# A change to a kernel

A Trainium2 kernel in raw Bass. Each change is traced through the code before it is run; then its result is given, and at the end why.

## The inputs

From the reference program:

~~~python
D_MODEL = 1024
BATCH = 1
SEQ = 256
DEPTH = 2
CHUNK = 64
Q_BLOCK = 128
HEAD_DIM = 64
FOX_HEADS = 12
FOX_WIDTH = FOX_HEADS * HEAD_DIM
DIFF_HEADS = 6
DIFF_QK_WIDTH = DIFF_HEADS * 2 * HEAD_DIM
DIFF_V_DIM = 2 * HEAD_DIM
DIFF_V_WIDTH = DIFF_HEADS * DIFF_V_DIM
MEM_HEADS = 4
MEM_WIDTH = MEM_HEADS * HEAD_DIM
MEM_TOKENS = 256
MIX_WIDTH = FOX_WIDTH + MEM_WIDTH
ROPE_THETA = 500000.0
ROT_DIM = HEAD_DIM // 4
D_FF = 256 * ((8 * D_MODEL // 3 + 255) // 256)
N_EXPERTS = 8
TOP_K = 2
EXPERT_FF = 7 * D_MODEL // 2
N_A = DEPTH // 2
N_B = DEPTH - N_A
N_DENSE = (DEPTH + 1) // 2
N_MOE = DEPTH // 2
EPS = 1e-5
MAX_START = 4096
kernel_name = "yoco_fox_diffattn_mem_moe_trunk"
_drawn_inputs = setup_inputs
def setup_inputs(seed: int = 0) -> dict:
    key = jax.random.key(seed)
    ks = jax.random.split(key, 26)
    f32 = jnp.float32
    def w(k, shape, fan_in):
        return jax.random.normal(k, shape, f32) * (fan_in ** -0.5)
    def gain(k, shape):
        return 1.0 + 0.02 * jax.random.normal(k, shape, f32)
    start = jax.random.randint(ks[2], (BATCH, 1), 0, MAX_START, dtype=jnp.int32)
    positions = start + jnp.arange(SEQ, dtype=jnp.int32)[None, :]
    a_cols = 3 * FOX_WIDTH + FOX_HEADS + MEM_WIDTH
    return {
        "x": jax.random.normal(ks[0], (BATCH, SEQ, D_MODEL), f32),
        "mem": jax.random.normal(ks[1], (BATCH, MEM_TOKENS, D_MODEL), f32),
        "positions": positions,
        "mix_norm_g": gain(ks[3], (DEPTH, D_MODEL)),
        "ffn_norm_g": gain(ks[4], (DEPTH, D_MODEL)),
        "mem_norm_g": gain(ks[5], (DEPTH, D_MODEL)),
        "w_mem_kv": w(ks[6], (DEPTH, D_MODEL, 2 * MEM_WIDTH), D_MODEL),
        "w_out": w(ks[7], (DEPTH, MIX_WIDTH, D_MODEL), MIX_WIDTH),
        "w_in_a": w(ks[8], (N_A, D_MODEL, a_cols), D_MODEL),
        "b_forget": 0.1 * jax.random.normal(ks[9], (N_A, FOX_HEADS), f32),
        "w_q_b": w(ks[10], (N_B, D_MODEL, DIFF_QK_WIDTH + MEM_WIDTH), D_MODEL),
        "lambda_q1": 0.1 * jax.random.normal(ks[11], (N_B, HEAD_DIM), f32),
        "lambda_k1": 0.1 * jax.random.normal(ks[12], (N_B, HEAD_DIM), f32),
        "lambda_q2": 0.1 * jax.random.normal(ks[13], (N_B, HEAD_DIM), f32),
        "lambda_k2": 0.1 * jax.random.normal(ks[14], (N_B, HEAD_DIM), f32),
        "subln_g": gain(ks[15], (N_B, DIFF_V_DIM)),
        "kv_norm_g": gain(ks[16], (D_MODEL,)),
        "w_kv_shared": w(ks[17], (D_MODEL, DIFF_QK_WIDTH + DIFF_V_WIDTH), D_MODEL),
        "w_gate_up_dense": w(ks[18], (N_DENSE, D_MODEL, 2 * D_FF), D_MODEL),
        "w_down_dense": w(ks[19], (N_DENSE, D_FF, D_MODEL), D_FF),
        "w_router": w(ks[20], (N_MOE, D_MODEL, N_EXPERTS), D_MODEL),
        "w_gate_up_moe": w(ks[21], (N_MOE, N_EXPERTS, D_MODEL, 2 * EXPERT_FF), D_MODEL),
        "w_down_moe": w(ks[22], (N_MOE, N_EXPERTS, EXPERT_FF, D_MODEL), EXPERT_FF),
        "final_norm_g": gain(ks[23], (D_MODEL,)),
    }
def setup_inputs(seed=0):
    import zlib
    import numpy as np
    out = dict(_drawn_inputs(seed))
    spreads = {}
    factors = {'mem_norm_g': 5.764,
     'subln_g': 18.918,
     'kv_norm_g': 2.936,
     'final_norm_g': 8.448,
     'ffn_norm_g': 3.191}
    for name, (base, spread) in spreads.items():
        noise = np.random.default_rng([zlib.crc32(name.encode()), seed]).standard_normal(out[name].shape)
        drawn = base * np.exp(spread * noise) if base else spread * noise
        out[name] = __import__('jax').numpy.asarray(drawn.astype(out[name].dtype))
    for name, factor in factors.items():
        out[name] = (out[name] * factor).astype(out[name].dtype)
    return out
~~~

## The kernel

This version passes the check below. Parts that the changes do not touch are left out, as marked.

~~~python
import math
from contextlib import ExitStack
import concourse.bass as bass
from concourse import mybir
import numpy as np
P = 128
F32, F32R, BF16 = mybir.dt.float32, mybir.dt.float32r, mybir.dt.bfloat16
I32, U32 = mybir.dt.int32, mybir.dt.uint32
ALU, ACT, AX = mybir.AluOpType, mybir.ActivationFunctionType, mybir.AxisListType
D, SEQ, MEM = 1024, 256, 256
KC = D // P
NT = SEQ // P
HD = 64
FOX_H, DIFF_H, MEM_H = 12, 6, 4
FOX_W, MEM_W = FOX_H * HD, MEM_H * HD
DV = 2 * HD
D_FF, N_EXP, E_FF = 2816, 8, 3584
# ... lines 18 to 20 left out
EPS = 1e-5
# ... lines 22 to 27 left out
WIDE = 256
# ... lines 29 to 39 left out
U_MOE = U_KV + (P_END - P_KV)
MOE_STEPS = E_FF // 512
MOE_UNITS = 6 * MOE_STEPS
# ... lines 43 to 74 left out
def norm_count(n, t):
    return 2 * [0, 1, 3, 4, 6, 7].index(n) + t + 1
# ... lines 77 to 99 left out
def moe_pos(kind, j, a):
    if kind == "D":
        return (8 + 6 * j if j < MOE_STEPS - 1 else MOE_UNITS - 2) + a
# ... lines 103 to 108 left out
def tb_count(ps, use, final=False):
    if ps:
        return TB_USES.index(use) + 1 - 2 * (final and (use == "T6" or use[:4] == "back"))
    if use[:4] == "back":
        return TB0 + int(use[4])
    if use == "oneT":
        return TB_USES0.index("gather0") + 1
    return TB_USES0.index(use) + 1 - (final and use == "T6")
def tb_bank(ps, use):
# ... lines 118 to 124 stand in the diff
def build(nc, x, mem, positions, mix_norm_g, ffn_norm_g, mem_norm_g, w_mem_kv, w_out, w_in_a, b_forget, w_q_b,
          lambda_q1, lambda_k1, lambda_q2, lambda_k2, subln_g, kv_norm_g, w_kv_shared, w_gate_up_dense,
          w_down_dense, w_router, w_gate_up_moe, w_down_moe, final_norm_g, out):
    with ExitStack() as ctx:
        def sb(name, shape, dt=F32):
            return ctx.enter_context(nc.sbuf_tensor(name, shape, dt))
        def sem(name):
            return ctx.enter_context(nc.semaphore(name))
# ... lines 133 to 135 left out
        X = sb("X", [P, NT, D])
        hn = sb("hn", [P, NT, D])
        gain = sb("gain", [P, D])
        op_hi = [sb(f"op_hi{i}", [P, KC, SEQ], F32R) for i in range(2)]
        op_lo = [sb(f"op_lo{i}", [P, KC, SEQ], F32R) for i in range(2)]
        tok = sb("tok", [P, NT, D])
# ... lines 142 to 157 left out
        slot_ohT = sb("slot_ohT", [P, SEQ], F32R)
# ... lines 159 to 163 left out
        ye_hi, ye_lo = op_hi[1][:, :, P:2 * P], op_lo[1][:, :, P:2 * P]
# ... lines 165 to 190 left out
        stat = sb("stat", [P, 8, 4, NT])
# ... lines 192 to 212 left out
        tok_f = sb("tok_f", [P, NT, 2])
        tok_id = sb("tok_id", [P, NT, 2], F32R)
# ... lines 215 to 221 left out
        share = sb("share", [P, 2, NT])
        back_of = sb("back_of", [P, 2, NT], I32)
        over = sb("over", [P, 2])
        over_i = sb("over_i", [P, 1], I32)
        bank = [ctx.enter_context(nc.psum_tensor(f"bank{i}", [P, 512], F32)) for i in range(8)]
# ... lines 227 to 230 left out
        unit_used = sem("unit_used")
# ... lines 232 to 237 left out
        gain_in = sem("gain_in")
# ... lines 239 to 244 left out
        norm_ss, norm_var, norm_std = sem("norm_ss"), sem("norm_var"), sem("norm_std")
# ... lines 246 to 249 left out
        hn_ready = sem("hn_ready")
# ... lines 251 to 275 left out
        x_added = sem("x_added")
        logit_ready, top_ready, gate_exp = sem("logit_ready"), sem("top_ready"), sem("gate_exp")
        member_ready, rank_ready, route_ready = sem("member_ready"), sem("rank_ready"), sem("route_ready")
        oh_ready = sem("oh_ready")
        tb_ready = sem("tb_ready")
        ohT_out = sem("ohT_out")
        xg_hi_ready, xg_lo_ready = sem("xg_hi_ready"), sem("xg_lo_ready")
        ye_hi_ready, ye_lo_ready = sem("ye_hi_ready"), sem("ye_lo_ready")
# ... lines 284 to 292 stand in the diff
            return w.rearrange("(k p) n -> p k n", p=P)
        mem_kv_v = [rows(w_mem_kv[i]) for i in range(2)]
        in_a_v, q_b_v, kv_v = rows(w_in_a[0]), rows(w_q_b[0]), rows(w_kv_shared)
        out_v = [rows(w_out[i]) for i in range(2)]
# ... lines 297 to 319 left out
        def head_cols(p):
            what, i = PROJ[p]
            c = WIDE * (i % 2) + 2 * WIDE * (what == "qd")
            return hn[:, :, c:c + WIDE]
        def y1(buf, c):
            if c >= 6:
# ... lines 326 to 331 stand in the diff
            def load(c, turns, src, shape):
                if is_extra(c):
                    i = EXTRAS.index(c)
                    sp.wait_ge(o_tr, 3)
                    dst, landed = extra_slot[i].rearrange("p (k n) -> p k n", k=shape), extra_in[i]
                else:
                    r = ring(c)
                    if not (isinstance(turns, int) and r + RAW * turns < RAW):
                        sp.wait_ge(lo_ready, unit_at(r - RAW) + RAW * turns + 1)
                    dst, landed = raw[:, r % RAW, :].rearrange("p (k n) -> p k n", k=shape), raw_in[r % RAW]
                sp.dma_start(dst, src).then_inc(landed, 16)
            for t in range(NT):
                sp.dma_start(tok[:, t, :], mem[0, P * t:P * (t + 1), :]).then_inc(mem_in[t], 16)
            for p in range(P_KV):
                load(unit_of(p), 0, proj_source(p), 2 if PROJ[p][0] == "rows" else KC)
                if p == 0:
                    sp.dma_start(X[:], x[0].rearrange("(t p) d -> p t d", p=P)).then_inc(x_in, 16)
# ... lines 349 to 365 left out
            def expert_loads(ps):
                def expert(e, extra=False):
# ... lines 368 to 371 left out
                    def go(kind, j):
                        for a in range(2):
                            c = base + moe_pos(kind, j, a)
                            if kind == "D":
# ... lines 376 to 379 left out
                            if extra == is_extra(c):
                                load(c, turns, src, 2 if kind == "D" else 4)
                    for j in range(MOE_STEPS):
                        go("G", j)
                        go("U", j)
                        if j:
                            go("D", j - 1)
                        if not j and ps == 0 and not extra and isinstance(e, int) and e == 0:
                            expert(N_EXP - 1, extra=True)
                    go("D", MOE_STEPS - 1)
                expert(0)
                with sp.Fori(1, N_EXP - 1) as e:
# ... lines 392 to 405 stand in the diff
                     ffn_norm_g[1], final_norm_g]
            def load_gain(n, applied):
                pool.wait_ge(hn_ready, applied)
                g = gains[n].rearrange("(a d) -> a d", a=1)
                pool.dma_start(gain[:], g.to_broadcast([P, D])).then_inc(gain_in, 16)
# ... lines 411 to 457 left out
            pool.dma_start(gain[:], mem_norm_g[1:2, :].to_broadcast([P, D])).then_inc(mem_gain_in, 16)
# ... lines 459 to 463 left out
            g.iota(slot_no[:], pattern=[[1, SEQ]], base=0, channel_multiplier=0,
                   allow_small_or_imprecise_dtypes=True).then_inc(slots_ready, 1)
            g.iota(tok_f[:], pattern=[[P, NT], [0, 2]], base=0, channel_multiplier=1,
                   allow_small_or_imprecise_dtypes=True).then_inc(slots_ready, 1)
            pool.wait_ge(pv_ready, N0)
            pool.dma_start(mix_gain, mix_norm_g[1:2, :].to_broadcast([P, D])).then_inc(mix_gain_in, 16)
# ... lines 470 to 472 left out
            g.tensor_tensor(hn_lo[:, 0, :], hn[:, 0, :], hn_hi[:, 0, :].bitcast(F32), ALU.subtract).then_inc(hn_lo_ready, 1)
            load_gain(7, 28)
            for t in range(NT):
                pool.dma_start(hn_rows[P * t:P * (t + 1), :], hn[:, t, :]).then_inc(hn_saved, 16)
            pool.wait_ge(hn_saved, 16 * NT)
            for e in range(1, N_EXP):
# ... lines 479 to 481 left out
                pool.wait_ge(y_out, 2 * e)
# ... lines 483 to 494 left out
        def _(act):
            a = nc.scalar
            own = [0]
            def step(ins):
                own[0] += 1
                ins.then_inc(act_step, 1)
                act.wait_ge(act_step, own[0])
# ... lines 502 to 512 left out
            def sqrt_table():
                a.activation(warm[:], warm[:], ACT.Sqrt)
# ... lines 515 to 519 left out
            def norm_squares(n, src, ready):
                if n:
                    act.wait_ge(tr_ready, 4 * n)
                for t in range(NT):
                    act.wait_ge(ready[min(t, len(ready) - 1)], 16)
                    a.activation(hn[:, t, :], src[:, t, :], ACT.Square,
                                 accum_out=stat[:, n, 0, t:t + 1]).then_inc(norm_ss, 1)
# ... lines 527 to 532 left out
            def sum_norm(n, ready, base):
                for q in range(3):
                    sum_squares(q, ready, base)
                norm_sqrt(n, 0)
                sum_squares(3, ready, base)
                norm_sqrt(n, 1)
# ... lines 539 to 616 left out
            def exp1(g):
# ... lines 618 to 622 left out
                a.activation(pr[:, 0:w0], b[:, 0:w0], ACT.Exp, bias=negm[:, S1 + g, 0:1],
                             accum_out=rsum[:, S1 + g, 0:1])
                a.activation(pr[:, w0:w0 + w1], b[:, w0:w0 + w1], ACT.Exp, bias=negm[:, S1 + g, 1:2],
                             accum_out=rsum[:, S1 + g, 1:2]).then_inc(exp_done, 1)
# ... lines 627 to 635 left out
            def head_squares(h):
                act.wait_ge(o_out, h + 1)
                for t in range(NT):
                    i = 4 * (h // 2) + 2 * t + h % 2
                    ins = a.activation(o_sq[:, t, :], tok[:, t, DV * h:DV * (h + 1)], ACT.Square,
                                       accum_out=o_ss[:, 0, i:i + 1])
# ... lines 642 to 660 left out
            def ffn_silu(j, turns=0):
                act.wait_ge(unit_used, U_FFN + ffn_pos("G", j) + 1 + RAW * turns)
# ... lines 663 to 724 left out
            for t in range(NT):
                act.wait_ge(hn_ready, 26 + 2 * t)
                a.copy(hn_hi[:, t, :], hn[:, t, :]).then_inc(hn_hi_ready, 1)
# ... lines 728 to 730 left out
            def experts_act(ps):
                ub = U_MOE + ps * N_EXP * MOE_UNITS
                tb, turn = tb_start(ps), tb_turn(ps)
                hb = FFN_STEPS + MOE_STEPS * N_EXP * ps
                def halves(use, base, dst, done):
                    for i in range(2):
                        act.wait_ge(tb_ready, base + tb_count(ps, f"{use}{i}"))
# ... lines 738 to 745 stand in the diff
                    act.wait_ge(unit_used, ub + MOE_UNITS * e)
                    act.wait_ge(hn_saved, 16 * e + 16 * (NT - 1))
                    for i in range(2):
                        a.copy(ye_rows[:, 512 * i:512 * (i + 1)], bank[i][:]).then_inc(y_out, 1)
                def one_hot_T(e):
                    act.wait_ge(tb_ready, tb + turn * e + tb_count(ps, "oneT"))
                    a.copy(slot_ohT[:], bank[tb_bank(ps, "oneT")][:, 0:SEQ]).then_inc(ohT_out, 1)
                def expert(e, turns, first=False, final=False):
                    unit0 = ub + MOE_UNITS * (e if isinstance(e, int) else 1)
# ... lines 755 to 757 left out
                    def evac_T(j):
                        act.wait_ge(tb_ready, tb + turn * e + tb_count(ps, f"T{j}", final))
                        a.copy(h2T_hi[j % 2][:], bank[tb_bank(ps, f"T{j}")][:]).then_inc(h2_hi, 1)
                    def silu(j):
                        act.wait_ge(unit_used, ub + moe_pos("G", j, 1) + 1 + MOE_UNITS * e)
# ... lines 763 to 775 left out
                    for j in range(1, MOE_STEPS):
# ... lines 777 to 782 left out
                        hi("D", j - 1, 0)
                        silu(j)
                        hi("D", j - 1, 1)
                        if j == 1 and ps:
                            one_hot_T(e)
                    if not final:
# ... lines 789 to 791 left out
                    hi("D", MOE_STEPS - 1, 0)
                    evac_T(MOE_STEPS - 1)
                    hi("D", MOE_STEPS - 1, 1)
                halves("gather", tb - tb_count(ps, "gather1"), xg_hi, xg_hi_ready)
# ... lines 796 to 815 stand in the diff
            own = [0]
            def step(ins):
                own[0] += 1
                ins.then_inc(dve_step, 1)
                dve.wait_ge(dve_step, own[0])
# ... lines 821 to 829 left out
            def norm_mean(n, t, parts=0):
                dve.wait_ge(norm_ss, norm_count(n, t))
                if parts:
                    step(d.tensor_reduce(stat[:, n, 0, t:t + 1], ss_part[:, t, 0:parts], AX.X, ALU.add))
                d.tensor_scalar(stat[:, n, 1, t:t + 1], stat[:, n, 0, t:t + 1], 1.0 / D, EPS, ALU.mult,
                                ALU.add).then_inc(norm_var, 1)
            def norm_scale(n, t):
                dve.wait_ge(norm_std, norm_count(n, t))
                step(d.reciprocal(stat[:, n, 3, t:t + 1], stat[:, n, 2, t:t + 1]))
            def apply_gain(n, src, of, t, h):
# ... lines 840 to 845 left out
                else:
                    dve.wait_ge(gain_in, 16 * (n - 2 if n < 5 else n - 3))
                dst = tok if n == 5 else hn
                cols = slice(512 * h, 512 * (h + 1))
                g = bank[4 + 2 * n + h][:] if n < 2 else mix_gain[:, cols] if n == 5 else gain[:, cols]
                d.scalar_tensor_tensor(out=dst[:, t, cols], in0=src[:, t, cols], scalar=stat[:, of, 3, t:t + 1],
                                       in1=g, op0=ALU.mult, op1=ALU.mult).then_inc(hn_ready, 1)
# ... lines 853 to 861 left out
            def sum_norm(n, banks, ready, counts, done):
                for q in range(4):
                    if q == 3:
                        norm_mean(n, 0, 2)
                    t, cols = q // 2, slice(512 * (q % 2), 512 * (q % 2 + 1))
                    dve.wait_ge(ready[q], counts[q])
                    d.tensor_tensor(X[:, t, cols], X[:, t, cols], bank[banks + q][:], ALU.add).then_inc(done, 1)
                norm_scale(n, 0)
                apply_gain(n, X, n, 0, 0)
                norm_mean(n, 1, 2)
                apply_gain(n, X, n, 0, 1)
                norm_scale(n, 1)
                for h in range(2):
                    apply_gain(n, X, n, 1, h)
# ... lines 876 to 885 left out
            def take(p):
                what, i = PROJ[p]
                dve.wait_ge(unit_used, unit_of(p) + 1)
                b2 = bank[proj_bank(p)][:].rearrange("p (c n) -> p c n", c=2)
                cols = slice(WIDE * i, WIDE * (i + 1))
# ... lines 891 to 1244 left out
            def add_rows(q):
                t, cols = q // 2, slice(512 * (q % 2), 512 * (q % 2 + 1))
# ... lines 1247 to 1276 left out
            d.tensor_tensor(member_bf[:], oh[:, 0], oh[:, 1], ALU.add).then_inc(member_ready, 1)
            d.tensor_tensor(member[:, :, 0:N_EXP], oh[:, 0], oh[:, 1], ALU.add)
            step(d.tensor_tensor(gates[:, :, 0], top[:, :, 1], top[:, :, 0], ALU.subtract))
            d.tensor_tensor(gates[:, :, 0], gates[:, :, 0], stat[:, 6, 3, :], ALU.mult).then_inc(top_ready, 1)
            dve.wait_ge(hn_hi_ready, 2)
            d.tensor_tensor(hn_lo[:, 1, :], hn[:, 1, :], hn_hi[:, 1, :].bitcast(F32), ALU.subtract).then_inc(hn_lo_ready, 1)
# ... lines 1283 to 1285 left out
            def combine_weights():
# ... lines 1287 to 1312 left out
                d.tensor_copy(over_i[:], over[:, 1:2]).then_inc(route_ready, 1)
            def experts_dve(ps):
                ub = U_MOE + ps * N_EXP * MOE_UNITS
# ... lines 1316 to 1318 left out
                ab = 4 + NT * 2 + 4 - (0 if ps else 4 * N_EXP)
                yb = 1 - (0 if ps else N_EXP)
                def one_hot(e):
                    for t in range(NT):
                        ins = d.tensor_scalar(slot_oh[:, t, :], slot_no[:, P * ps:P * (ps + 1)],
                                              rank[:, t, bass.ds(e, 1)], member[:, t, bass.ds(e, 1)],
                                              ALU.is_equal, ALU.mult)
                    ins.then_inc(oh_ready, 1)
                def halves(use, count, hi, lo, ready, done):
                    for i in range(2):
                        dve.wait_ge(ready, count + i + 1)
                        b = bank[tb_bank(ps, f"gather{i}")] if use == "gather" else bank[i]
                        d.tensor_tensor(lo[:, 4 * i:4 * i + 4, :], b[:].rearrange("p (c n) -> p c n", c=4),
                                        hi[:, 4 * i:4 * i + 4, :].bitcast(F32), ALU.subtract).then_inc(done, 1)
                def output_lo(e):
                    halves("output", 2 * (yb + e) - 2, ye_hi, ye_lo, ye_hi_ready, ye_lo_ready)
                def add_back(e, i):
                    t, h = i // 2, i % 2
                    cols = slice(512 * h, 512 * (h + 1))
                    dve.wait_ge(tb_ready, tb + turn * e - turn
                                + tb_count(ps, f"back{i}", isinstance(e, int) and e == N_EXP))
                    dve.wait_ge(x_added, ab + 4 * e - 4)
# ... lines 1341 to 1352 stand in the diff
                        if not (first and ps == 0 and moe_pos(kind, j, k) < 3):
                            split_lo(unit0 + moe_pos(kind, j, k), turns)
                    def evac_T(j):
                        dve.wait_ge(h2_hi, hb + MOE_STEPS * e + j + 1)
                        d.tensor_tensor(h2T_lo[j % 2][:], bank[tb_bank(ps, f"T{j}")][:], h2T_hi[j % 2][:].bitcast(F32),
                                        ALU.subtract).then_inc(h2_lo, 1)
                    def mul(j):
                        dve.wait_ge(unit_used, ub + moe_pos("U", j, 1) + 1 + MOE_UNITS * e)
                        dve.wait_ge(silu_done, hb + MOE_STEPS * e + j + 1)
                        if j >= 2:
                            dve.wait_ge(tb_ready, tb + turn * e + tb_count(ps, f"T{j - 2}"))
                        elif not first:
                            dve.wait_ge(tb_ready, tb + turn * e - turn + tb_count(ps, "T6"))
                        d.tensor_tensor(h2[j % 2][:], gate_act[j % 2][:], bank[3 + 2 * (j % 2)][:],
                                        ALU.mult).then_inc(mul_done, 1)
                    lo("G", 0, 0)
                    lo("G", 0, 1)
                    if ps and not first:
                        output_lo(e)
                    lo("U", 0, 0)
                    lo("U", 0, 1)
                    if ps and not first:
                        add_back(e, 0)
                        add_back(e, 1)
                    lo("G", 1, 0)
                    if ps and not first:
                        add_back(e, 2)
                        add_back(e, 3)
                    mul(0)
                    for j in range(1, MOE_STEPS):
# ... lines 1383 to 1387 left out
                        if j == 5 and ps == 0 and not final:
                            dve.wait_ge(rows_ready, e + 1)
                            d.tensor_copy(row_of[:], bank[2][:, 0:1]).then_inc(rows_out, 1)
                        lo("U", j, 1)
                        if j == 3 and not final:
# ... lines 1393 to 1400 stand in the diff
                    if not final:
                        halves("gather", xb + 2 + 2 * e, xg_hi, xg_lo, xg_hi_ready, xg_lo_ready)
                    lo("D", MOE_STEPS - 1, 0)
                    evac_T(MOE_STEPS - 1)
                    lo("D", MOE_STEPS - 1, 1)
# ... lines 1406 to 1408 left out
                halves("gather", xb, xg_hi, xg_lo, xg_hi_ready, xg_lo_ready)
                if ps == 0:
                    split_lo(U_MOE + 2)
                    combine_weights()
# ... lines 1413 to 1442 stand in the diff
            def product(dst, pairs, start=True, stop=True):
                n = len(pairs)
                for i, ((sh, sl), (mh, ml)) in enumerate(pairs):
                    m.matmul(dst, sh, mh, start=start and i == 0, stop=False)
                    m.matmul(dst, sh, ml, start=False, stop=False)
                    last = m.matmul(dst, sl, mh, start=False, stop=stop and i == n - 1)
                return last
            def norm_transposes(n):
                if n and n != 2:
                    pe.wait_ge(fill_lo, int(FILL[NORM_FILL[n] - 1]))
                for g in range(4):
# ... lines 1454 to 1456 left out
                    pe.wait_ge(hn_ready, 4 * n + g + 1)
                    for c in range(4):
                        k = 4 * h + c
                        last = m.transpose(bank[g][:, P * c:P * (c + 1)], hn[:, t, P * k:P * (k + 1)], ident[:])
                    last.then_inc(tr_ready, 1)
            def project(p, parts=(0, 1)):
# ... lines 1463 to 1480 left out
                for c in parts:
                    dst = b[:, WIDE * c:WIDE * (c + 1)]
                    sl = slice(P * c, P * (c + 1))
                    if what in ("mk", "q", "k", "qm"):
                        last = product(dst, [((wh[:, k, sl], wl[:, k, sl]), (hi[:, k, :], lo[:, k, :]))
                                             for k in range(KC)])
                    else:
                        last = product(dst, [((hi[:, k, sl], lo[:, k, sl]), (wh[:, k, :], wl[:, k, :]))
                                             for k in range(KC)])
                if 1 in parts:
                    last.then_inc(unit_used, 1)
            def out_rows(p, parts=(0, 1)):
                _, i = PROJ[p]
                u = unit_of(p)
                first, final = p in (P_OUT0, P_OUT1), p in (P_M1 - 1, P_END - 1)
# ... lines 1496 to 1509 left out
                for t in parts:
                    sl = slice(P * t, P * (t + 1))
                    for h in range(2):
                        cols = slice(512 * h, 512 * (h + 1))
                        last = product(bank[4 + 2 * t + h][:],
                                       [((y(op_hi, 2 * i + k, sl), y(op_lo, 2 * i + k, sl)),
                                         (wh[:, k, cols], wl[:, k, cols])) for k in range(2)], start=first, stop=final)
                        if final and not (t == 1 and h == 1):
                            last.then_inc(acc_ready, 1)
# ... lines 1519 to 1525 left out
            def small_transposes(dst, n):
                for t in range(NT):
                    last = m.transpose(dst[:, n * t:n * (t + 1)], small_T[0:n, P * t:P * (t + 1)], ident[0:n, 0:n])
# ... lines 1529 to 1571 left out
            def values0_pair(s):
# ... lines 1573 to 1581 left out
                for k in range(2):
                    for i in range(2):
                        rows_i = slice(HD * i, HD * (i + 1))
                        cols = slice(HD * (h + i), HD * (h + i + 1))
# ... lines 1586 to 1742 left out
            def ffn_down(j, it=0, moved=0, first=False, final=False, parts=(0, 1)):
# ... lines 1744 to 1749 left out
                for t in parts:
                    for h in range(2):
                        cols = slice(512 * h, 512 * (h + 1))
                        sls = [slice(WIDE * k + P * t, WIDE * k + P * (t + 1)) for k in range(2)]
                        last = product(bank[2 * t + h][:],
# ... lines 1755 to 1818 left out
            for g in range(4):
                t, h = g // 2, g % 2
                pe.wait_ge(x_out, 5 + g)
                for c in range(4):
                    k = 4 * h + c
                    last = m.transpose(bank[g][:, P * c:P * (c + 1)], X[:, t, P * k:P * (k + 1)], ident[:])
                last.then_inc(tr_ready, 1)
            pe.wait_ge(router_hi, 2)
            hi, lo = op_hi[FILL_BUF[7]], op_lo[FILL_BUF[7]]
            for t in range(NT):
# ... lines 1829 to 1831 left out
                for k in range(KC):
                    m.matmul(b, hi[:, k, sl], router[:, k, :], start=k == 0, stop=False)
                    last = m.matmul(b[:, 0:N_EXP], lo[:, k, sl], router[:, k, 0:N_EXP], start=False, stop=k == KC - 1)
            last.then_inc(logit_ready, 1)
# ... lines 1836 to 1842 left out
            def experts_pe(ps):
                ub = U_MOE + ps * N_EXP * MOE_UNITS
                hb = FFN_STEPS + MOE_STEPS * N_EXP * ps
                xb = 2 * N_EXP * ps
                ab = 4 + NT * 2 + 4 - (0 if ps else 4 * N_EXP)
# ... lines 1848 to 1852 left out
                def gather(waits):
                    for i in range(2):
# ... lines 1855 to 1857 left out
                        for c in range(4):
                            cols = slice(P * (4 * i + c), P * (4 * i + c + 1))
                            for t in range(NT):
                                last = one_pass(b[:, P * c:P * (c + 1)], hn_hi[:, t, cols], hn_lo[:, t, cols],
                                                slot_oh[:, t, :], slot_oh[:, t, :], t == 0, t == NT - 1)
                        last.then_inc(tb_ready, 1)
                def gather_rows(e):
                    for i in range(2):
# ... lines 1866 to 1868 left out
                        for c in range(4):
                            k = 4 * i + c
                            last = m.transpose(b[:, P * c:P * (c + 1)], xg_rows[:, P * k:P * (k + 1)], ident[:])
                        last.then_inc(tb_ready, 1)
                def back(e, parts):
                    if 0 in parts:
                        pe.wait_ge(ye_lo_ready, 2 * (yb + e))
                        pe.wait_ge(ohT_out, yb + e)
                    for i in parts:
                        after_last = isinstance(e, int) and e == N_EXP
                        s, val = [(h2_lo, hb + MOE_STEPS * e - 1) if after_last else (xg_lo_ready, xb + 2 * e + 2),
                                  (h2_lo, hb + MOE_STEPS * e),
                                  (x_added, ab + 4 * e - 3), (x_added, ab + 4 * e - 2)][i]
                        pe.wait_ge(s, val)
                        t, h = i // 2, i % 2
                        oneT = slot_ohT[:, P * t:P * (t + 1)]
                        one_pass(bank[tb_bank(ps, f"back{i}")][:].rearrange("p (c n) -> p c n", c=4), oneT, oneT,
                                 ye_hi[:, 4 * h:4 * h + 4, :], ye_lo[:, 4 * h:4 * h + 4, :], True,
                                 True).then_inc(tb_ready, 1)
                def one_hot_transposes():
                    for t in range(NT):
# ... lines 1890 to 1895 stand in the diff
                        pe.wait_ge(lo_ready, c + MOE_UNITS * e + 1)
                        wh = whi[:, c % SPLIT, :].rearrange("p (k n) -> p k n", k=4)
                        wl = wlo[:, c % SPLIT, :].rearrange("p (k n) -> p k n", k=4)
                        product(bank[2 + 2 * (j % 2) + (kind == "U")][:],
                                [((xg_hi[:, 4 * a + k, :], xg_lo[:, 4 * a + k, :]), (wh[:, k, :], wl[:, k, :]))
                                 for k in range(4)], start=a == 0, stop=a == 1).then_inc(unit_used, 1)
                    def down(j, a):
                        c = ub + moe_pos("D", j, a)
                        pe.wait_ge(h2_lo, hb + MOE_STEPS * e + j + 1)
                        pe.wait_ge(lo_ready, c + MOE_UNITS * e + 1)
                        wh = whi[:, c % SPLIT, :].rearrange("p (k n) -> p k n", k=2)
                        wl = wlo[:, c % SPLIT, :].rearrange("p (k n) -> p k n", k=2)
                        for h in range(2):
                            cols = slice(512 * h, 512 * (h + 1))
                            sls = [slice(P * (2 * a + k), P * (2 * a + k + 1)) for k in range(2)]
                            last = product(bank[h][:],
# ... lines 1912 to 1917 stand in the diff
                        if j == MOE_STEPS - 1 and not ps:
                            pe.wait_ge(*((ohT_out, 1) if final else (xg_lo_ready, xb + 2 * e + 3)))
                        elif not ps:
                            pe.wait_ge(h2_lo, hb + MOE_STEPS * e + max(j - 1, 0))
                        elif j == 0:
                            pe.wait_ge(x_added, ab + 4 * e)
                        elif j == 2:
                            pe.wait_ge(ohT_out, yb + e + 1)
                        elif j == MOE_STEPS - 1 and final:
# ... lines 1927 to 1931 left out
                        for c in range(4):
                            last = m.transpose(bank[tb_bank(ps, f"T{j}")][:, P * c:P * (c + 1)],
                                               h2[j % 2][:, P * c:P * (c + 1)], ident[:])
                        last.then_inc(tb_ready, 1)
                    for j in range(MOE_STEPS):
# ... lines 1937 to 1946 left out
                        if j == 5 and ps == 0 and not final:
                            pe.wait_ge(oh_ready, e + 2)
                            for t in range(NT):
                                last = m.matmul(bank[2][:, 0:2], slot_oh[:, t, :], tok_id[:, t, :], start=t == 0,
                                                stop=t == NT - 1)
                            last.then_inc(rows_ready, 1)
# ... lines 1953 to 1961 left out
                        if j == MOE_STEPS - 1 and not final and ps == 0:
                            gather_rows(e)
                        elif j == MOE_STEPS - 1 and not final:
                            gather([[(oh_ready, ob + e + 2), (h2_lo, hb + MOE_STEPS * e + 5)],
                                    [(h2_lo, hb + MOE_STEPS * e + 6)]])
                        if j == 1 and not ps and not first:
                            pe.wait_ge(y_out, 2 * e)
# ... lines 1969 to 1975 left out
                pe.wait_ge(hn_lo_ready, NT)
                gather([[(oh_ready, ob + 1)], []])
                expert(0, first=True)
# ... lines 1979 to 1988 stand in the diff
        "w_q_b", "lambda_q1", "lambda_k1", "lambda_q2", "lambda_k2", "subln_g", "kv_norm_g", "w_kv_shared",
        "w_gate_up_dense", "w_down_dense", "w_router", "w_gate_up_moe", "w_down_moe", "final_norm_g"]
def kernel(**inputs):
# ... lines 1992 to 2000 left out
    args.append(nc.dram_tensor("out_0_dram", (1, SEQ, D), F32, kind="ExternalOutput").ap())
# ... lines 2002 to 2004 left out
~~~

## The check

Each version is built for the chip and then run in the instruction-level simulator with its race detector on. The run must end, and the outputs must be finite and agree with the reference within bounds. A version can fail by a data race, a semaphore race, a deadlock, NaN or inf, wrong values, a read of memory that it has not written, or a refusal by the build. The simulator fills memory that was never written with NaN and refuses most reads of bytes that still belong to an earlier tile.

## Change 1, to the kernel above

~~~diff
--- before.py
+++ after.py
@@ -118,7 +118,7 @@
     if ps:
         return 6 + tb_count(1, use) % 2
     if use[:4] == "back":
-        return 7 - int(use[4]) % 2
+        return (7, 6, 2, 3)[int(use[4])]
     return 6 if use == "oneT" else 6 + int(use[-1]) % 2
 S1, R1 = N0, N0
 N_SMALL = 8
@@ -284,9 +284,8 @@
         hn_hi_ready, hn_lo_ready = sem("hn_hi_ready"), sem("hn_lo_ready")
         slots_ready = sem("slots_ready")
         hn_saved = sem("hn_saved")
-        y_out, back_in = sem("y_out"), sem("back_in")
+        y_out, back_in, y_half = sem("y_out"), sem("back_in"), sem("y_half")
         rows_ready, rows_out, rows_in = sem("rows_ready"), sem("rows_out"), sem("rows_in")
-        x_final = sem("x_final")
         out_done = sem("out_done")
         act_step, dve_step = sem("act_step"), sem("dve_step")
         def rows(w):
@@ -326,6 +325,9 @@
                 home = (h2T_hi if buf is op_hi else h2T_lo)[0]
                 return home[:, SEQ * (c - 6):SEQ * (c - 5)]
             return buf[KV_BUF][:, c, :]
+        def load_flag(engine):
+            engine.wait_ge(route_ready, 1)
+            return engine.value_load(over_i[0:1, 0:1], min_val=0, max_val=1)
         block = ctx.enter_context(nc.Block())
         @block.sync
         def _(sp):
@@ -392,14 +394,14 @@
                     expert(e)
                 expert(N_EXP - 1)
             expert_loads(0)
-            sp.wait_ge(route_ready, 1)
-            flag = sp.value_load(over_i[0:1, 0:1], min_val=0, max_val=1)
+            flag = load_flag(sp)
             with sp.If(flag == 1):
                 expert_loads(1)
-            for t in range(NT):
-                sp.wait_ge(hn_ready, 30 + 2 * t)
-                sp.dma_start(out[0, P * t:P * (t + 1), :], hn[:, t, :]).then_inc(out_done, 16)
-            sp.wait_ge(out_done, 16 * NT)
+            for g in range(2 * NT):
+                t, cols = g // 2, slice(512 * (g % 2), 512 * (g % 2 + 1))
+                sp.wait_ge(hn_ready, 29 + g)
+                sp.dma_start(out[0, P * t:P * (t + 1), cols], hn[:, t, cols]).then_inc(out_done, 16)
+            sp.wait_ge(out_done, 16 * 2 * NT)
         @block.gpsimd
         def _(pool):
             gains = [mem_norm_g[0], mix_norm_g[0], mem_norm_g[1], ffn_norm_g[0], kv_norm_g, mix_norm_g[1],
@@ -738,8 +740,11 @@
                         a.copy(dst[:, 4 * i:4 * i + 4, :],
                                bank[tb_bank(ps, f"{use}{i}")][:].rearrange("p (c n) -> p c n", c=4)).then_inc(done, 1)
                 def output_hi(e):
-                    act.wait_ge(unit_used, ub + MOE_UNITS * e)
                     for i in range(2):
+                        if ps or i:
+                            act.wait_ge(unit_used, ub + MOE_UNITS * e)
+                        else:
+                            act.wait_ge(y_half, 1)
                         a.copy(ye_hi[:, 4 * i:4 * i + 4, :],
                                bank[i][:].rearrange("p (c n) -> p c n", c=4)).then_inc(ye_hi_ready, 1)
                 def output_rows(e):
@@ -796,20 +801,21 @@
                 expert(0, 0, first=True)
                 with act.Fori(1, N_EXP - 1) as e:
                     expert(e, (MOE_UNITS // RAW) * e - MOE_UNITS // RAW)
+                flag = None if ps else load_flag(act)
                 expert(N_EXP - 1, 0, final=True)
+                if ps:
+                    output_hi(N_EXP)
+                return flag, output_hi
+            flag, output_hi = experts_act(0)
+            with act.If(flag == 1):
                 output_hi(N_EXP)
-            experts_act(0)
-            act.wait_ge(route_ready, 1)
-            flag = act.value_load(over_i[0:1, 0:1], min_val=0, max_val=1)
-            with act.If(flag == 1):
                 experts_act(1)
-            sqrt_table()
-            act.wait_ge(x_final, 1)
-            for t in range(NT):
-                a.activation(hn[:, t, :], X[:, t, :], ACT.Square, accum_out=stat[:, 7, 0, t:t + 1]).then_inc(norm_ss, 1)
-            for t in range(NT):
-                act.wait_ge(norm_var, norm_count(7, t))
-                a.activation(stat[:, 7, 2, t:t + 1], stat[:, 7, 1, t:t + 1], ACT.Sqrt).then_inc(norm_std, 1)
+                sqrt_table()
+                sum_norm(7, x_added, 4 + NT * 2 + 4 * N_EXP)
+            with act.If(flag == 0):
+                sqrt_table()
+                output_hi(N_EXP)
+                sum_norm(7, x_added, 4 + NT * 2)
         @block.vector
         def _(dve):
             d = nc.vector
@@ -1341,12 +1347,11 @@
                     d.scalar_tensor_tensor(out=X[:, t, cols], in0=bank[tb_bank(ps, f"back{i}")][:],
                                            scalar=comb[:, t, bass.ds(e - 1, 1)], in1=X[:, t, cols],
                                            op0=ALU.mult, op1=ALU.add).then_inc(x_added, 1)
-                def add_stored(i):
+                def add_stored(i, t):
                     dve.wait_ge(back_in, 16 * NT * (i + 1))
                     dve.wait_ge(x_added, 4 + NT * i)
-                    for t in range(NT):
-                        d.scalar_tensor_tensor(out=X[:, t, :], in0=hn[:, t, :], scalar=share[:, i, t:t + 1],
-                                               in1=X[:, t, :], op0=ALU.mult, op1=ALU.add).then_inc(x_added, 1)
+                    d.scalar_tensor_tensor(out=X[:, t, :], in0=hn[:, t, :], scalar=share[:, i, t:t + 1],
+                                           in1=X[:, t, :], op0=ALU.mult, op1=ALU.add).then_inc(x_added, 1)
                 def expert(e, turns, first=False, final=False):
                     unit0 = ub + MOE_UNITS * (e if isinstance(e, int) else 1)
                     def lo(kind, j, k):
@@ -1393,8 +1398,8 @@
                             if ps:
                                 dve.wait_ge(tb_ready, tb + turn * e + tb_count(ps, "oneT"))
                             one_hot(e + 1)
-                        if j in (2, 4) and final and not ps:
-                            add_stored(j // 2 - 1)
+                        if 2 <= j <= 5 and final and not ps:
+                            add_stored((j - 2) // NT, (j - 2) % NT)
                         lo("D", j - 1, 0)
                         lo("D", j - 1, 1)
                         mul(j)
@@ -1413,30 +1418,47 @@
                 expert(0, 0, first=True)
                 with dve.Fori(1, N_EXP - 1) as e:
                     expert(e, (MOE_UNITS // RAW) * e - MOE_UNITS // RAW)
+                flag = None if ps else load_flag(dve)
                 expert(N_EXP - 1, 0, final=True)
+                if ps:
+                    output_lo(N_EXP)
+                    for i in range(4):
+                        add_back(N_EXP, i)
+                    dve.wait_ge(x_added, ab + 4 * N_EXP)
+                return flag, output_lo, add_back
+            dve.wait_ge(slots_ready, 2)
+            d.tensor_copy(tok_id[:], tok_f[:])
+            flag, output_lo, add_back = experts_dve(0)
+            def final_gain(t, h):
+                cols = slice(512 * h, 512 * (h + 1))
+                d.scalar_tensor_tensor(out=hn[:, t, cols], in0=X[:, t, cols], scalar=stat[:, 7, 3, t:t + 1],
+                                       in1=gain[:, cols], op0=ALU.mult, op1=ALU.mult).then_inc(hn_ready, 1)
+            steps = own[0]
+            with dve.If(flag == 1):
                 output_lo(N_EXP)
                 for i in range(4):
                     add_back(N_EXP, i)
-                dve.wait_ge(x_added, ab + 4 * N_EXP)
-            dve.wait_ge(slots_ready, 2)
-            d.tensor_copy(tok_id[:], tok_f[:])
-            experts_dve(0)
-            dve.wait_ge(route_ready, 1)
-            flag = dve.value_load(over_i[0:1, 0:1], min_val=0, max_val=1)
-            with dve.If(flag == 1):
+                dve.wait_ge(x_added, 4 + NT * 2 + 4)
                 experts_dve(1)
-            d.memset(over[:, 1:2], 0.0).then_inc(x_final, 1)
-            dve.wait_ge(gain_in, 16 * 4)
-            for t in range(NT):
-                dve.wait_ge(norm_ss, norm_count(7, t))
-                d.tensor_scalar(stat[:, 7, 1, t:t + 1], stat[:, 7, 0, t:t + 1], 1.0 / D, EPS, ALU.mult,
-                                ALU.add).then_inc(norm_var, 1)
-                dve.wait_ge(norm_std, norm_count(7, t))
-                step(d.reciprocal(stat[:, 7, 3, t:t + 1], stat[:, 7, 2, t:t + 1]))
+                for t in range(NT):
+                    norm_mean(7, t, 2)
+                    norm_scale(7, t)
+                    for h in range(2):
+                        final_gain(t, h)
+            own[0] = steps
+            with dve.If(flag == 0):
+                output_lo(N_EXP)
+                for i in range(3):
+                    add_back(N_EXP, i)
+                norm_mean(7, 0, 2)
+                add_back(N_EXP, 3)
+                norm_scale(7, 0)
+                final_gain(0, 0)
+                norm_mean(7, 1, 2)
+                final_gain(0, 1)
+                norm_scale(7, 1)
                 for h in range(2):
-                    cols = slice(512 * h, 512 * (h + 1))
-                    d.scalar_tensor_tensor(out=hn[:, t, cols], in0=X[:, t, cols], scalar=stat[:, 7, 3, t:t + 1],
-                                           in1=gain[:, cols], op0=ALU.mult, op1=ALU.mult).then_inc(hn_ready, 1)
+                    final_gain(1, h)
         @block.tensor
         def _(pe):
             m = nc.tensor
@@ -1890,6 +1912,16 @@
                         last = m.transpose(bank[tb_bank(ps, "oneT")][:, P * t:P * (t + 1)],
                                            slot_oh[:, t, :].bitcast(F32), ident[:])
                     last.then_inc(tb_ready, 1)
+                def back_last():
+                    pe.wait_ge(ohT_out, 1)
+                    for i in range(4):
+                        t, h = i // 2, i % 2
+                        b = bank[tb_bank(0, f"back{i}")][:].rearrange("p (c n) -> p c n", c=4)
+                        oneT = slot_ohT[:, P * t:P * (t + 1)]
+                        pe.wait_ge(ye_hi_ready, h + 1)
+                        m.matmul(b, oneT, ye_hi[:, 4 * h:4 * h + 4, :], start=True, stop=False)
+                        pe.wait_ge(ye_lo_ready, h + 1)
+                        m.matmul(b, oneT, ye_lo[:, 4 * h:4 * h + 4, :], start=False, stop=True).then_inc(tb_ready, 1)
                 def expert(e, first=False, final=False):
                     def up(kind, j, a):
                         c = ub + moe_pos(kind, j, a)
@@ -1912,6 +1944,8 @@
                                            [((h2T_hi[j % 2][:, s], h2T_lo[j % 2][:, s]),
                                              (wh[:, k, cols], wl[:, k, cols])) for k, s in enumerate(sls)],
                                            start=j == 0 and a == 0, stop=j == MOE_STEPS - 1 and a == 1)
+                            if final and not ps and j == MOE_STEPS - 1 and a == 1 and h == 0:
+                                last.then_inc(y_half, 1)
                         last.then_inc(unit_used, 1)
                     def h2_transposes(j):
                         pe.wait_ge(mul_done, hb + MOE_STEPS * e + j + 1)
@@ -1979,10 +2013,12 @@
                 with pe.Fori(1, N_EXP - 1) as e:
                     expert(e)
                 expert(N_EXP - 1, final=True)
-                back(N_EXP, range(4))
+                if ps:
+                    back(N_EXP, range(4))
+                else:
+                    back_last()
             experts_pe(0)
-            pe.wait_ge(route_ready, 1)
-            flag = pe.value_load(over_i[0:1, 0:1], min_val=0, max_val=1)
+            flag = load_flag(pe)
             with pe.If(flag == 1):
                 experts_pe(1)
 _INS = ["x", "mem", "positions", "mix_norm_g", "ffn_norm_g", "mem_norm_g", "w_mem_kv", "w_out", "w_in_a", "b_forget",
~~~

### Trace

1. Hunks in order.
- `tb_bank`: pass-0 `back0..3` use banks 7, 6, 2, 3 instead of 7, 6, 7, 6.
- Semaphores: `y_half` added, `x_final` dropped. `load_flag` added (`route_ready`, `over_i`).
- SP: output leaves in four half-row DMAs on `hn_ready` 29 to 32; `out_done` reaches 64.
- ACT: `output_hi` half 0 waits `y_half`; flag load moves before the final expert; the tail becomes two `If` blocks using `sum_norm(7, x_added, ...)`.
- DVE: `add_stored` is split over j = 2..5; flag load moves; the tail splits in two with `final_gain`; the `over` memset and old final norm go, with their waits.
- PE: `back_last`, the `y_half` increment, and the flag load.

2. Banks 2 and 3: can `back2` or `back3` overwrite live gate or up data? For j = 6, `up` writes bank 2 + 0 = 2 (G) and 3 (U). `silu(6)` frees bank 2. `mul(6)` waits `silu_done`, reads bank 3 and increments `mul_done`. `h2_transposes(6)` opens with `pe.wait_ge(mul_done, hb + MOE_STEPS * e + j + 1)`. The later `back_last` is therefore ordered after both reads.

3. Banks 7 and 6: T5 used bank 7, T6 bank 6. `down(j)` waits `h2_lo` for its step, and DVE's `h2_lo` follows ACT's `h2_hi`. Both evacuations are over before `back_last`. The pass-0 one-hot transpose is also in bank 6; its reader increments `ohT_out`, which final T6 waits for.

4. Does pass 1 overwrite banks 2 and 3 while pass-0 `add_back(8, 2)` or `(8, 3)` reads them? In the flag-1 branch DVE executes `dve.wait_ge(x_added, 4 + NT * 2 + 4)`, which is 12, before `experts_dve(1)`. The one-hot for expert 0 comes after it, and PE's first pass-1 gather waits `(oh_ready, ob + 1)`. This orders the reads before the writes.

5. `y_half`: at j = 6, a = 1, h = 0 the last product stops bank 0's group and increments it once. The Trainium skill's tensor-engine page says matmuls complete in program order and an engine-attached increment fires at completion. ACT then reads bank 0 while PE writes bank 1. Half 1 waits `unit_used` at `ub + 42*8`, after bank 1 finishes. DVE's `output_lo` waits `ye_hi_ready` 1, then 2, so ACT has left each bank before DVE reads it. No bank is shared at once.

6. `back_last`: for i = 0..3, h = 0, 1, 0, 1; waits on `ye_hi_ready` and `ye_lo_ready` are 1, 2, 1, 2. Each is incremented exactly twice in pass 0. The high matmul has `start=True`, the low has `stop=True`, and each bank holds one group. `slot_ohT` is covered by `ohT_out` 1. Both ACT branches and both DVE branches produce these halves, so PE does not block in either.

7. `add_stored(i, t)`: j = 2, 3, 4, 5 give (0,0), (0,1), (1,0), (1,1). Waits are `back_in` 32, 32, 64, 64 and `x_added` 4, 4, 6, 6. The first two raise `x_added` from 4 to 6, the next two to 8. `add_back` has ab = 4 + 4 + 4 - 32 = -20, so its wait is -20 + 32 - 4 = 8. It closes. The Pool lines that reload `hn` between shares are left out, but the count at which both share-0 reads are finished is still 6.

8. Tail, flag 0. The four `add_back` calls raise `x_added` to 9, 10, 11, 12, matching ACT base 8 plus quarters. DVE does three, then `norm_mean(7, 0, 2)` waits `norm_ss` 11. ACT needs 9 and 10 for that. ACT's third quarter needs 11, already supplied, and the first square root needs `norm_var` from DVE. DVE next executes `add_back(N_EXP, 3)`, releasing ACT's fourth quarter. There is no cycle. `sum_squares` and `norm_sqrt` bodies are left out, so their scratch destination is not checked.

9. Tail, flag 1. Pass-1 ab is 12, and eight experts add 32, ending at 44. ACT base 4 + 4 + 32 = 40 gives 41 to 44 for the last four additions. DVE reaches `norm_mean` after its wait on 44. `own[0] = steps` restores the count for the untaken-branch code, so `dve_step` waits match either branch.

10. Flag and dropped memset: `load_flag` waits `route_ready` 1, incremented by the `over_i` copy. No printed later use needs the memset; its only signal, `x_final`, is gone along with its wait.

11. Output DMAs: `hn_ready` was 28; `final_gain` order (0,0), (0,1), (1,0), (1,1) gives 29 to 32. SP's `29 + g` selects the same half. `out_done` receives four sixteens, and SP waits for 64.

12. Operands of `final_gain`: `X`, `stat[:, 7, 3]` and `gain`. X quarters follow the DVE additions and ACT's round trip through `norm_ss`. The reciprocal passes through `step`. Who fills `gain`? Pool runs `load_gain(7, 28)`, whose DMA writes `gain[:]` and does `.then_inc(gain_in, 16)`. The prior tail had `dve.wait_ge(gain_in, 16 * 4)`. The diff removes it. `final_gain` contains no wait, and neither new branch has one.

13. Is that wait replaced transitively? The printed `apply_gain` formula `16 * (n - 2 if n < 5 else n - 3)` gives 16, 32, 48 for norms 3, 4, 6; only norm 7 would need 64, and norm 7 does not pass through `apply_gain`. DVE calls `norm_mean` and `norm_scale`, which apart from DVE's own `step` wait only on `norm_ss` and `norm_std`. Their producers on ACT follow X, not the gain load. DVE also waits on `back_in`, and Pool waits on `hn_saved`, both for later DMAs. The Trainium skill's DMA page says a later DMA does not establish that an earlier one finished writing, even on the same engine and queue; only the full completion semaphore does. So those waits do not order the gain write.

14. Could a hidden line hold the wait? Some DVE and Pool expert lines are left out and unchanged. The printed lines show none, and the only printed 64-count wait on `gain_in` was the removed one. Long elapsed time would normally make the values right, so NaN or stale gain is less likely than an ordering report.

15. Weighing: bank reuse, split output, counters and branches close. The remaining fault is `in1=gain[:, cols]` in `final_gain` against Pool's unawaited `gain` DMA, present in both branches. The forecast is a data race on SBUF `gain`; doubt remains over omitted waits and over whether the detector credits queue order.

Verdict before the run: it fails with a data race (chance of passing: 30 in 100).

### Result

The version passed the check.

## Why change 1 passed

A near version failed with a semaphore race:

~~~text
SemaphoreRace: DVE (I-4716) waits for semaphore $194 back_in >= 16, which can be met by Pool (I-1362) (incremented it to 16) and also by Pool (I-1365) (incremented it to 32): on hardware the wait may pass after either.
~~~

From that version to this one:

~~~diff
--- before.py
+++ after.py
@@ -1349,5 +1349,5 @@
                                            op0=ALU.mult, op1=ALU.add).then_inc(x_added, 1)
                 def add_stored(i, t):
-                    dve.wait_ge(back_in, 16 * (NT * i + t + 1))
+                    dve.wait_ge(back_in, 16 * NT * (i + 1))
                     dve.wait_ge(x_added, 4 + NT * i)
                     d.scalar_tensor_tensor(out=X[:, t, :], in0=hn[:, t, :], scalar=share[:, i, t:t + 1],
@@ -1434,4 +1434,5 @@
                 d.scalar_tensor_tensor(out=hn[:, t, cols], in0=X[:, t, cols], scalar=stat[:, 7, 3, t:t + 1],
                                        in1=gain[:, cols], op0=ALU.mult, op1=ALU.mult).then_inc(hn_ready, 1)
+            steps = own[0]
             with dve.If(flag == 1):
                 output_lo(N_EXP)
@@ -1445,4 +1446,5 @@
                     for h in range(2):
                         final_gain(t, h)
+            own[0] = steps
             with dve.If(flag == 0):
                 output_lo(N_EXP)
~~~

The easiest place to break is the split `add_stored(i, t)`. The change runs it four times, at j = 2 to 5, and it is tempting to wait for one DMA per call. The near version did so with `16 * (NT * i + t + 1)`, giving 16, 32, 48, 64. The message says `back_in >= 16` can be met by Pool I-1362 or by Pool I-1365.

The DMA page gives the rule: with two DMAs in flight on one semaphore, early engine increments of the second can fill the count before the first has landed.

The passing line `16 * NT * (i + 1)` waits for 32, 32, 64, 64. Each value is the running total at the end of a pair, and Pool issues the second pair only after both share-0 reads are finished, so no partial mixture meets it. The original kernel used the same expression, which protected its unsplit form.

The missing `gain_in` wait is likely covered by these same waits. Pool issues `load_gain(7, 28)` first. The page says every SWDGE DMA posts from all 16 engines, each increment landing only after that engine's earlier writes, so `back_in` at its full count implies that `gain` has landed.

`own[0] = steps` also matters: without it the flag-0 branch would wait for `dve_step` increments made only in the untaken branch. The message does not show that; not run.

On a chip. No chip run of this version is shown, and a pass in the simulator leaves that open.

The trace in hindsight. Step 13 went wrong. It held that waits on later Pool DMAs "do not order the gain write". It took the page's warning about a later DMA as covering every case. That warning is about data descriptors, whose writes may finish out of order; a semaphore increment is a strongly ordered write. The page's case of a later count that says nothing about an earlier DMA is an HWDGE DMA on one engine, where the sequencer fills in the rest of the 16. The later `hn_saved` and `back_in` DMAs are issued from Pool, so they are SWDGE: all 16 engines post, by strongly ordered writes.

The printed order was enough to see a path: `load_gain(7, 28)`, then the `hn_saved` DMAs with Pool's own wait `pool.wait_ge(hn_saved, 16 * NT)`. The later `back_in` increments, on which `add_stored` waits, also come from Pool. Both `final_gain` branches follow those waits.

Step 15 then ranked this removed wait as the remaining fault. The passing version lacks the wait and passed.

Step 7 computed 32, 32, 64, 64 correctly but never asked why a per-tile count of 16 would be unsafe, which is what the near version's run shows.

To carry over. When a loop over two DMA-filled tiles is split into separate calls, keep each wait at the full total of all DMAs that may be in flight on that semaphore, unless the increments left out are ordered after the wait or after the increments it counts. When a SWDGE completion wait is removed, check whether a later full-count wait on a SWDGE DMA issued afterwards already covers it before calling a race.
